# A change to a kernel

A Trainium2 kernel in Tile. Each change is traced through the code before it is run; then its result is given, and at the end why.

## The inputs

From the reference program:

~~~python
D_MODEL = 1024
BATCH = 1
SEQ = 2048
DEPTH = 2
DEC_BATCH = 1
DEC_SEQ = 512
PAST_LEN = 128
N_EVEN = (DEPTH + 1) // 2
N_ODD = DEPTH // 2
A_HEAD_DIM = 128
A_W = D_MODEL // 2
A_HEADS = A_W // A_HEAD_DIM
B_KEY_DIM = 64
B_VAL_DIM = 128
B_HEADS = (D_MODEL // 2) // B_VAL_DIM
B_K_W = B_HEADS * B_KEY_DIM
B_V_W = B_HEADS * B_VAL_DIM
GK_RANK = 16
GLA_GATE_NORM = 16.0
C_HEAD_DIM = 64
C_W = D_MODEL // 2
C_HEADS = C_W // C_HEAD_DIM
C_KV_HEADS = C_HEADS // 4
C_GROUP = C_HEADS // C_KV_HEADS
C_KV_W = C_KV_HEADS * C_HEAD_DIM
WINDOW = 128
ATT_BLOCK = 128
ROPE_THETA = 10000.0
D_HEAD_DIM = 64
D_W = D_MODEL // 2
D_HEADS = D_W // D_HEAD_DIM
W_RANK = 32
A_RANK = 32
RWKV_LN_EPS = 64e-5
CHUNK = 64
ALPHA = (2 * DEPTH) ** 0.25
BETA = (8 * DEPTH) ** -0.25
EV_SIZES = (A_W, A_W, A_W, A_W, A_W, B_K_W, B_K_W, B_V_W, GK_RANK, GK_RANK, B_V_W)
EV_IN = sum(EV_SIZES)
D_SIZES = (D_W, D_W, D_W, W_RANK, W_RANK, A_RANK, D_W)
D_SLAB = sum(D_SIZES)
OD_IN = sum(OD_SIZES)
~~~

The reference program's inputs, by name, type and shape:

~~~text
x_prompt: float32 [1, 2048, 1024]
x_sample: float32 [1, 512, 1024]
c_prompt: float32 [1, 1024]
c_sample: float32 [1, 1024]
ev_w_mod: float32 [1, 1024, 3072]
ev_b_mod: float32 [1, 3072]
ev_w_in: float32 [1, 1024, 4128]
hgrn_lb_logits: float32 [2, 2, 512]
hgrn_norm: float32 [1, 512]
gla_w_gk: float32 [1, 2, 16, 256]
gla_b_gk: float32 [1, 2, 256]
gla_norm: float32 [1, 512]
ev_w_out: float32 [1, 1024, 1024]
ev_ln_g: float32 [1, 1024]
ev_ln_b: float32 [1, 1024]
od_w_mod: float32 [1, 1024, 3072]
od_b_mod: float32 [1, 3072]
od_w_in: float32 [1, 1024, 3424]
swa_sink: float32 [1, 8]
rwkv_mix: float32 [1, 2, 2144]
rwkv_w0: float32 [1, 2, 512]
rwkv_w_w2: float32 [1, 2, 32, 512]
rwkv_a0: float32 [1, 512]
rwkv_a_w2: float32 [1, 32, 512]
rwkv_k_k: float32 [1, 512]
rwkv_k_a: float32 [1, 512]
rwkv_r_k: float32 [1, 512]
rwkv_ln_w: float32 [1, 512]
rwkv_ln_b: float32 [1, 512]
od_w_out: float32 [1, 1024, 1024]
od_ln_g: float32 [1, 1024]
od_ln_b: float32 [1, 1024]
~~~

## The kernel

This version passes the check below. Parts that the changes do not touch are left out, as marked.

~~~python
import math
from contextlib import ExitStack
import numpy as np
import concourse.bass as bass
import concourse.tile as tile
from concourse import mybir
from concourse._compat import with_exitstack
F32 = mybir.dt.float32
F32R = mybir.dt.float32r
I32 = mybir.dt.int32
BF16 = mybir.dt.bfloat16
AF = mybir.ActivationFunctionType
# ... lines 13 to 16 left out
KT = 8
NB = 512
CH = 128
# ... lines 20 to 32 left out
class Common:
    def __init__(self, ctx, tc, a, seqs):
# ... lines 35 to 39 left out
        for s, (o, n) in enumerate(seqs):
            self.blk_seq += [s] * (n // NB)
        nc = self.nc
        self.const = ctx.enter_context(tc.tile_pool(name="const", bufs=1))
        self.dram = ctx.enter_context(tc.tile_pool(name="dram", bufs=1, space=DRAM))
# ... lines 45 to 48 left out
        self.ident = self.load_const("ident", [128, 128])
        self.ones = self.const.tile([128, 128], F32, name="onesm")
        nc.vector.memset(self.ones, 1.0 / 128.0)
    def add(self, lane, gen):
        self.lanes.setdefault(lane, []).append(gen)
    def tick(self, n=1):
        for _ in range(n):
            for q in list(self.lanes.values()):
                while q:
# ... lines 58 to 62 left out
    def urgent(self, gen, offset):
        while True:
            with self.tc.high_priority(offset):
                try:
                    next(gen)
                except StopIteration:
                    return
            yield
    def drain(self, lane=None):
        while any(self.lanes.get(lane, []) if lane else [x for q in self.lanes.values() for x in q]):
# ... lines 73 to 76 left out
    def pool(self, ctx, name, bufs=1, side=None):
        return ctx.enter_context(self.tc.tile_pool(name=name, bufs=bufs, side=side, reuse_waits="tile"))
# ... lines 79 to 90 left out
    def tt(self, out, a, b, op, eng=None):
        (eng or self.nc.vector).tensor_tensor(out=out, in0=a, in1=b, op=op)
# ... lines 93 to 100 left out
    def mm(self, out, lhsT, rhs, start=True, stop=True):
        self.nc.tensor.matmul(out=out, lhsT=lhsT, rhs=rhs, start=start, stop=stop)
    def tr(self, out, in_):
        n = in_.shape[0]
        self.nc.tensor.transpose(out, in_, self.ident[0:n, 0:n])
# ... lines 106 to 114 left out
    def proj(self, w, h, ticks=1):
        hi, lo, n = w
        hh, hl = h
        ps = self.pp.tile([128, NB], F32, tag="pp", name="pp")
        for k in range(KT):
            if k in (0, 3, 6):
                self.tick(ticks)
            self.mm(ps[0:n], hi[:, k, 0:n], hh[:, k], start=(k == 0), stop=False)
            self.mm(ps[0:n], hi[:, k, 0:n], hl[:, k], start=False, stop=False)
            self.mm(ps[0:n], lo[:, k, 0:n], hh[:, k], start=False, stop=(k == KT - 1))
        return ps
    def mod_init(self):
        nc, a = self.nc, self.a
        S = len(self.seqs)
        c = self.const.tile([128, KT, S], F32, name="cT")
        nc.sync.dma_start(out=c, in_=a["cT"])
        self.cs = self.const.tile([128, KT, S], F32, name="cS")
        self.act(self.cs, c, AF.Sigmoid)
        self.tt(self.cs, c, self.cs, ALU.mult)
        self.mod = [self.const.tile([128, 24, S], F32, name=f"mod{l}") for l in range(2)]
        self.bmT = [self.load_const(f"bmodT{l}", [128, 24]) for l in range(2)]
    def mod_tiles(self, l, w, t0, nt):
        S = len(self.seqs)
        ps = self.pt.tile([128, nt, S], F32, tag="t", name="mps")
        for t in range(nt):
            for k in range(KT):
                self.mm(ps[:, t], w[:, k, t * 128:t * 128 + 128], self.cs[:, k], start=(k == 0), stop=(k == KT - 1))
        self.tt(self.mod[l][:, t0:t0 + nt], ps, self.bmT[l][:, t0:t0 + nt].unsqueeze(2).to_broadcast([128, nt, S]), ALU.add)
# ... lines 143 to 168 left out
    def gate_rows(self, l, pool):
# ... lines 170 to 172 left out
        for s in range(len(self.seqs)):
            g = pool.tile([128, 1024], F32, name=f"gt{s}")
            for hf in range(2):
                ps = self.psum()
                for j in range(4):
                    k = 4 * hf + j
                    dg = pool.tile([128, 128], F32, tag="dg", bufs=2, name="dg")
                    self.ts(dg, self.ident, self.mod[l][:, 16 + k, s:s + 1], None, ALU.mult)
                    self.mm(ps[:, j * 128:(j + 1) * 128], ones, dg)
                self.act(g[:, hf * NB:(hf + 1) * NB], ps, AF.Identity, bias=1.0)
            out.append(g)
        return out
    def out_proj(self, l, o_scr, x_src, emit_tile):
        tc, nc, a = self.tc, self.nc, self.a
        with ExitStack() as ctx:
# ... lines 188 to 205 left out
            for b in range(self.nblk):
# ... lines 207 to 211 left out
                for t in range(4):
                    tok = b * NB + t * 128
                    sl = slice(t * 128, t * 128 + 128)
# ... lines 215 to 218 left out
                    for hf in range(2):
                        cs = slice(hf * NB, hf * NB + NB)
                        ps = self.pp.tile([128, NB], F32, tag="pp", name="pp")
                        for k in range(KT):
                            if k in (0, 4):
                                self.tick()
                            self.mm(ps, oh[:, k, sl], whi[k][:, cs], start=(k == 0), stop=False)
                            self.mm(ps, oh[:, k, sl], wlo[k][:, cs], start=False, stop=False)
                            self.mm(ps, ol[:, k, sl], whi[k][:, cs], start=False, stop=(k == KT - 1))
                        self.tt(y[:, cs], ps, gt[s][:, cs], ALU.mult)
                        self.stt(y[:, cs], xt[:, cs], ALPHA, y[:, cs], ALU.mult, ALU.add)
                        nc.vector.bn_stats(st[:, hf], y[:, cs])
                    self.add("L", self.ln_tail(b, t, y, st, lng, lnb, emit_tile, (wk, sm)))
            self.drain()
    def ln_tail(self, b, t, y, st, lng, lnb, emit_tile, pools):
# ... lines 234 to 241 left out
        h = slice(0, 512)
        g = slice(512, 1024)
# ... lines 244 to 249 left out
class Even(Common):
# ... lines 251 to 258 left out
    def even_layer(self, mk_emit):
# ... lines 260 to 264 left out
        with ExitStack() as ctx:
# ... lines 266 to 269 left out
            self.rp = self.pool(ctx, "rp")
# ... lines 271 to 336 left out
        return self.wk.tile([128, n], dt, tag=tag, bufs=bufs, name=tag)
    def rt(self, tag):
        return self.rp.tile([128, NB], F32, tag=tag, bufs=5 if tag in ("qb", "dS") else 6, name=tag)
    def decay(self, lf, rows, rev, b, bc, cols, nch0):
# ... lines 341 to 350 left out
        self.tt(bc[rows].rearrange("p (c t) -> p c t", t=CH), b3,
                b3[:, :, mid:mid + 1].to_broadcast([bs.shape[0], 4, CH]), ALU.subtract)
        nc.vector.tensor_copy(cols[rows, nch0:nch0 + 4, 0], b3[:, :, mid])
        nc.vector.tensor_copy(cols[rows, nch0:nch0 + 4, 1], bc[rows].rearrange("p (c t) -> p c t", t=CH)[:, :, end])
    def silu_from(self, ps, out, tag="sg"):
# ... lines 356 to 358 left out
    def att(self, kf, qf, kb, qb):
# ... lines 360 to 362 left out
        H = 64
        pa = self.pt.tile([128, 4, 128], F32, tag="t", name="pa")
        pb = self.pt.tile([128, 4, 64], F32, tag="t", name="pb")
        for c in range(4):
# ... lines 367 to 369 left out
            A, B, W = slice(o, o + H), slice(o + H, o + CH), slice(o, o + CH)
            self.mm(pa[0:H, c], kf[:, A], qf[:, W])
            self.mm(pa[H:CH, c], kb[:, B], qb[:, W])
            self.mm(pb[0:H, c], kb[:, A], qb[:, A])
            self.mm(pb[H:CH, c], kf[:, B], qf[:, B])
        mA = self.mask_a[:].bitcast(I32).unsqueeze(1).to_broadcast([128, 4, 64])
        mB = self.mask_b[:].bitcast(I32).unsqueeze(1).to_broadcast([128, 4, 64])
# ... lines 377 to 379 left out
        nc.scalar.copy(at[0:H, :, H:CH], pa[0:H, :, H:CH])
        nc.scalar.copy(at[H:CH, :, 0:H], pa[H:CH, :, 0:H])
# ... lines 382 to 385 left out
    def tok_major(self, src, tag, eng):
        ps = self.psum()
        for c in range(4):
            self.tr(ps[:, c * CH:(c + 1) * CH], src[:, c * CH:(c + 1) * CH])
        t = self.wt(tag)
        (self.nc.scalar.copy if eng == "a" else self.nc.vector.tensor_copy)(t, ps)
        return t
    def post(self, o, col, b):
# ... lines 394 to 399 left out
        ps = self.psum()
        self.mm(ps, self.ones, sq)
        rs = self.wt("sq2")
        self.act(rs, ps, AF.Ln, bias=self.eps6)
# ... lines 404 to 418 left out
    def hgrn(self, h):
        nc, a = self.nc, self.a
        W = [self.w_tile(a["w0"], h * 640 + 128 * j, 128) for j in range(5)]
        nch = self.T // CH
        cols = [self.sm.tile([128, nch, 2], F32, tag=f"cl{d}", name=f"cl{d}") for d in range(2)]
        every = slice(0, 128)
        for s, (o0, n) in enumerate(self.seqs):
            live, state = {}, {"z": None, "done": False}
            b0, b1 = o0 // NB, (o0 + n) // NB
            for b in range(b0, b1):
# ... lines 429 to 431 left out
                E, K, Q = {}, {}, {}
# ... lines 433 to 450 left out
                nc.scalar.copy(vT, ps)
# ... lines 452 to 454 left out
                for d in range(2):
                    Q[d] = self.wt("q0", bufs=2) if d == 0 else qb
                    self.stt(Q[d], q, self.nol[:, d, h:h + 1], E[d], ALU.mult, ALU.mult)
# ... lines 458 to 461 left out
                self.add("P", self.hgrn_block(h, b, c0, K, Q, vT, oT, dSb, cols, state, b == b1 - 1))
            self.add("B", self.hgrn_back(h, b0, b1, live, cols, state))
    def hgrn_block(self, h, b, c0, K, Q, vT, oT, dSb, cols, state, last):
# ... lines 465 to 471 left out
        at = yield from self.att(K[0], Q[0], K[1], Q[1])
        for d in range(2):
            p = self.psum()
            for c in range(4):
                sl = slice(c * CH, c * CH + CH)
                self.mm(p[:, sl], kt[d][:, sl], vtok[:, sl])
            if d == 0:
                dsf = self.wt("dsf")
                nc.scalar.copy(dsf, p)
            else:
                nc.scalar.copy(dSb, p)
            yield
        po = self.po.tile([128, NB], F32, tag="o", name="po")
        for c in range(4):
            sl = slice(c * CH, c * CH + CH)
# ... lines 487 to 496 left out
            self.mm(po[:, sl], vtok[:, sl], at[:, c], start=True, stop=z is None)
            if z is not None:
                self.mm(po[:, sl], st, Q[0][:, sl], start=False, stop=True)
            state["z"] = zn
            yield
        nc.scalar.copy(oT, po)
# ... lines 503 to 505 left out
    def hgrn_back(self, h, b0, b1, live, cols, state):
        nc = self.nc
        while not state["done"]:
            yield
        z = None
        for b in reversed(range(b0, b1)):
# ... lines 512 to 514 left out
            for c in reversed(range(4)):
                cc = b * 4 + c
                sl = slice(c * CH, c * CH + CH)
                em, eg = cols[1][:, cc, 0:1], cols[1][:, cc, 1:2]
                zn = self.wk.tile([128, 128], F32, tag="zb", bufs=2, name="zb")
                if z is not None:
# ... lines 521 to 525 left out
                    self.mm(po[:, sl], st, qb[:, sl])
# ... lines 527 to 529 left out
            w = slice(0, 3 * CH) if lastb else slice(0, NB)
# ... lines 531 to 533 left out
    def gla(self, h):
# ... lines 535 to 538 left out
        W = [self.w_tile(a["w0"], base + 128 * j, 128) for j in range(3)]
        nch = self.T // CH
        cols = self.sm.tile([128, nch, 2], F32, tag="cl0", name="cl0")
        HF = (slice(0, 64), slice(64, 128))
        for s, (o0, n) in enumerate(self.seqs):
            live, state = {}, {"done": False}
            b0, b1 = o0 // NB, (o0 + n) // NB
            for b in range(b0, b1):
# ... lines 547 to 550 left out
                if h == 0:
# ... lines 552 to 554 left out
                    nc.scalar.copy(zl[64:96], zl[0:32])
# ... lines 556 to 560 left out
                nc.scalar.copy(vT, ps)
                pz = self.psum()
                self.mm(pz, self.gw[:, h * 128:h * 128 + 128], zl)
# ... lines 564 to 590 left out
    def gla_block(self, h, k, q, vT, oT, dS, state, last):
# ... lines 592 to 598 left out
        for c in range(4):
            sl = slice(c * CH, c * CH + CH)
            self.mm(p[:, sl], kt[:, sl], vtok[:, sl])
        nc.scalar.copy(dS, p)
        yield
        po = self.po.tile([128, NB], F32, tag="o", name="po")
        for c in range(4):
            sl = slice(c * CH, c * CH + CH)
            self.mm(po[:, sl], vtok[:, sl], at[:, c])
        nc.scalar.copy(oT, po)
        if last:
            state["done"] = True
        yield
    def gla_back(self, h, b0, b1, live, cols, state):
        nc = self.nc
        HF = (slice(0, 64), slice(64, 128))
        while not state["done"]:
            yield
        z = [None, None]
        for i in range(4 * (b1 - b0)):
            for d in range(2):
                rows = HF[d]
                c = 4 * b0 + i if d == 0 else 4 * b1 - 1 - i
                zn = self.wk.tile([128, 128], F32, tag=f"zg{d}", bufs=2, name="zg")
                dS = live[c // 4][2].rearrange("p (c v) -> p c v", v=CH)[rows, c % 4]
                em, eg = cols[rows, c, 0:1], cols[rows, c, 1:2]
                if z[d] is None:
                    self.ts(zn[rows], dS, eg, None, ALU.mult)
                    nc.vector.memset(dS, 0.0)
                else:
                    self.stt(zn[rows], z[d][rows], em, dS, ALU.mult, ALU.add)
                    self.ts(zn[rows], zn[rows], eg, None, ALU.mult)
                    self.act(dS, z[d][rows], AF.Copy, scale=em)
                z[d] = zn
            if i % 2:
                yield
        for b in range(b0, b1):
            oT, qd, dS = live[b]
            po = self.po.tile([128, NB], F32, tag="o", name="po")
            for c in range(4):
                sl = slice(c * CH, c * CH + CH)
                self.mm(po[:, sl], dS[:, sl], qd[:, sl])
            self.tt(oT, po, oT, ALU.add)
            yield from self.post(oT, 4 + h, b)
def odd_cols():
    out = []
    for g in range(2):
        out += list(range(256 * g, 256 * g + 256))
        out += list(range(512 + 64 * g, 512 + 64 * g + 64))
        out += list(range(640 + 64 * g, 640 + 64 * g + 64))
        out += list(range(768 + 256 * g, 768 + 256 * g + 256))
    base = 1280
    sw = list(range(64, 128)) + list(range(0, 64))
    for p in range(4):
        for off, perm in ((0, None), (512, None), (1024, sw), (1632, sw)):
            o = base + off + 128 * p
            out += [o + j for j in (perm or range(128))]
    out += list(range(base + 1536, base + 1632))
    return np.array(out)
RC = 64
# ... lines 659 to 664 stand in the diff
        nc = self.nc
        self.x1_scr = self.dram.tile([self.T, 1024], F32, name="x1_scr")
        self.h1_scr = self.dram.tile([self.nblk, 2, 128, KT, NB], F32, name="h1_scr")
        def emit(b, t, y, pools):
            wk, sm = pools
            s = self.blk_seq[b]
            tok = b * NB + t * 128
            nc.sync.dma_start(out=self.x1_scr[tok:tok + 128, :], in_=y)
            h = wk.tile([128, KT, 128], F32, tag="h1", bufs=1, name="h1")
            hh = wk.tile([128, KT, 128], F32R, tag="h1h", bufs=1, name="h1h")
            hl = wk.tile([128, KT, 128], F32R, tag="h1l", bufs=1, name="h1l")
            for hf in range(2):
                ps = self.psum()
                for j in range(4):
                    k = hf * 4 + j
                    self.tr(ps[:, j * 128:(j + 1) * 128], y[:, k * 128:(k + 1) * 128])
                for j in range(4):
                    k = hf * 4 + j
                    sc, sh = self.mod[1][:, 8 + k, s:s + 1], self.mod[1][:, k, s:s + 1]
                    if hf == 0:
                        self.act(h[:, k], ps[:, j * 128:(j + 1) * 128], AF.Identity, bias=sh, scale=sc)
                    else:
                        self.ts(h[:, k], ps[:, j * 128:(j + 1) * 128], sc, sh, ALU.mult, ALU.add)
                yield
            self.act(hh, h, AF.Copy)
            self.tt(hl, h, hh, ALU.subtract, nc.gpsimd)
            ts = slice(t * 128, t * 128 + 128)
            nc.sync.dma_start(out=self.h1_scr[b, 0, :, :, ts], in_=hh[:].bitcast(F32))
            nc.sync.dma_start(out=self.h1_scr[b, 1, :, :, ts], in_=hl[:].bitcast(F32))
            yield
        return emit
    def get_h1(self, b):
        hh = self.hp.tile([128, KT, NB], F32R, tag="hh", name="hh")
        hl = self.hp.tile([128, KT, NB], F32R, tag="hl", name="hl")
        self.nc.sync.dma_start(out=hh[:].bitcast(F32), in_=self.h1_scr[b, 0])
        self.nc.sync.dma_start(out=hl[:].bitcast(F32), in_=self.h1_scr[b, 1])
        return hh, hl
    def rwkv_consts(self):
        nc, a = self.nc, self.a
        self.mixv = self.load_const("mix", [128, 17, 2])
        self.mixc = self.const.tile([128, 17], F32, name="mixc")
        self.tt(self.mixc, self.mixv[:, :, 0], self.mixv[:, :, 1], ALU.add)
        self.ts(self.mixc, self.mixc, -1.0, 1.0, ALU.mult, ALU.add)
        self.rv = self.load_const("rvec", [128, 8, 4])
        self.omka = self.const.tile([128, 4], F32, name="omka")
        self.ts(self.omka, self.rv[:, 4], -1.0, 1.0, ALU.mult, ALU.add)
        self.bones = self.load_const("bones", [128, 128])
        self.swones = self.load_const("swones", [128, 128])
        self.tiny = self.cst("k8ln2", 8.0 * math.log(2.0))
        self.eps64 = self.cst("eps64", 64e-5)
        nb = self.nblk
        self.z_scr = self.dram.tile([4, 2, nb, 128, 8, 256], F32, name="z_scr")
        self.v_scr = self.dram.tile([4, 2, nb, 64, 8, 128], F32, name="v_scr")
# ... lines 718 to 730 left out
    def layer1_proj(self):
        tc, nc, a = self.tc, self.nc, self.a
        T = self.T
        with ExitStack() as ctx:
            mkp = lambda n, b: ctx.enter_context(tc.tile_pool(name=n, bufs=b, space=PSUM, reuse_waits="tile"))
# ... lines 736 to 741 left out
            cp = self.pool(ctx, "cp1")
            lw = cp.tile([96, 3, 512], F32R, name="lw_s")
# ... lines 744 to 751 left out
            rst = cp.tile([128, 8, 65], BF16, name="rst65")
# ... lines 753 to 756 left out
            for d in range(2):
                t = cp.tile([128, 8, 65], F32, name=f"sf{d}")
# ... lines 759 to 763 left out
            for p, al in passes:
                rj = [] if p is None else ([4] if p == 0 else []) + [1, 0, 2, 3]
                W = {}
# ... lines 767 to 771 left out
                for s, (o0, n) in enumerate(self.seqs):
                    prev = None
                    for b in range(o0 // NB, (o0 + n) // NB):
                        h = self.get_h1(b)
                        z = {}
                        while self.rows_out > 1:
                            self.tick()
                        for j in rj:
# ... lines 780 to 782 left out
                            nc.scalar.copy(t[0:m, 1:NB + 1], ps[0:m])
# ... lines 784 to 789 left out
                        if prev is not None and rj:
                            self.add("R", self.rwkv_rows(p, *prev))
                            self.rows_out += 1
                        prev = (b, z)
                        for g, j in al:
                            while len(self.lanes.get("R", [])) > 3:
# ... lines 796 to 799 left out
                            nc.scalar.copy(x, ps)
                            self.add("R", self.attn_rows(g, b, j, x))
                    if rj:
                        for j, t in prev[1].items():
                            nc.gpsimd.memset(t[:, NB + 1:NB + 2], 0.0)
                        self.add("R", self.rwkv_rows(p, *prev))
                        self.rows_out += 1
            self.drain()
    def attn_rows(self, g, b, j, x):
# ... lines 809 to 819 left out
        sw = self.tmp()
        for r in range(0, m, 32):
            o = r + 32 if r % 64 == 0 else r - 32
            nc.sync.dma_start(out=sw[o:o + 32], in_=x[r:r + 32])
# ... lines 824 to 827 left out
        if j == 2:
            vp = self.psum()
            for c in range(4):
                self.tr(vp[:, c * 128:(c + 1) * 128], x[:, c * 128:(c + 1) * 128])
            vt = self.tmp()
            v4 = vt[:, 0:256].rearrange("p (c j) -> p c j", j=64)
            nc.scalar.copy(v4, vp.rearrange("p (c j) -> p c j", j=128)[:, :, 64:128])
# ... lines 835 to 839 left out
        self.tt(sw[0:m], sw[0:m], sin[0:m], ALU.mult)
        yield
        self.tt(xc[0:m], xc[0:m], sw[0:m], ALU.add)
# ... lines 843 to 847 left out
        for i, t in enumerate((hi, lo)):
# ... lines 849 to 865 left out
        return self.wk.tile([128, n], dt, tag=tag, bufs=bufs, name=tag)
    def tmp(self):
        return self.wk.tile([128, NB], F32, tag="tmp", bufs=TMP1, name="tmp")
    def rwkv_rows(self, p, b, z):
# ... lines 870 to 872 left out
        H0, H1 = slice(0, 64), slice(64, 128)
        if p == 0:
# ... lines 875 to 883 left out
            for j in range(3):
                r = slice(32 * j, 32 * j + 32)
# ... lines 886 to 896 left out
        ps = self.psum()
        self.mm(ps, self.bones, sq)
# ... lines 899 to 904 left out
        for j in range(3):
# ... lines 906 to 908 left out
            self.mm(ps, self.lw[:, j, p * 128:p * 128 + 128], t)
# ... lines 910 to 927 left out
        nc.scalar.copy(X2[H0], km[H0])
        nc.scalar.copy(X1[H1], km[H1])
# ... lines 930 to 934 left out
        ps = self.psum()
        self.mm(ps, self.swones, t)
# ... lines 937 to 942 left out
        for d in range(2):
# ... lines 944 to 949 left out
            self.act(e1, G, AF.Exp, scale=-DEC)
            e2 = self.wk.tile([128, 8, 64], F32, tag="e2", bufs=1, name="e2")
            self.act(e2, G[:, :, 1:65], AF.Exp, scale=DEC)
            vv = v
            if d == 1:
                vv = self.tmp()
                nc.scalar.copy(vv, v[:, ::-1])
            yield
            nc.vector.tensor_copy(self.ecol[:, p, d, db * 8:db * 8 + 8], e1[:, :, 64])
            Z = self.wk.tile([128, 8, 256], F32, tag="Z", bufs=1, name="Z")
            self.tt(Z[:, :, 0:64], view(kk), e1[:, :, 0:64], ALU.mult)
            self.tt(Z[:, :, 64:128], view(r), e1[:, :, 1:65], ALU.mult, nc.gpsimd)
            self.tt(Z[:, :, 128:192], view(X1), e2, ALU.mult)
            self.tt(Z[:, :, 192:256], view(X2), e2, ALU.mult)
            nc.sync.dma_start(out=self.z_scr[p, d, db], in_=Z)
            yield
            vp = self.psum()
            for c in range(4):
                self.tr(vp[:, c * 128:(c + 1) * 128], vv[:, c * 128:(c + 1) * 128])
            vt = self.tmp()
            nc.scalar.copy(vt, vp)
            v4 = vt.rearrange("p (c j) -> p c j", j=128)
            for o in range(2):
                nc.sync.dma_start(out=self.v_scr[p, d, db, :, o::2], in_=v4[64 * o:64 * o + 64])
            yield
        self.rows_out -= 1
    def layer1_core(self):
        tc, nc, a = self.tc, self.nc, self.a
        with ExitStack() as ctx:
            cp = self.pool(ctx, "cp2")
            lp = self.pool(ctx, "lp2")
            self.wk = self.pool(ctx, "wk2", bufs=2)
            self.ap = self.pool(ctx, "ap2", bufs=2)
            mkp = lambda n, b: ctx.enter_context(tc.tile_pool(name=n, bufs=b, space=PSUM, reuse_waits="tile"))
            pg, pr, pT, pc = mkp("pg", 1), mkp("pr", 1), mkp("pT", 2), mkp("pc", 1)
            self.pa = mkp("pa", 2)
            self.pt = pr
            mk = cp.tile([128, 2, 64], F32, name="mk")
            nc.sync.dma_start(out=mk, in_=a["mk"])
            mS = mk[:, 0:1].to_broadcast([128, 4, 64])
            mI = mk[:, 1:2].to_broadcast([128, 4, 64])
            mb = cp.tile([128, 4, 16], F32, name="mkb")
            nc.sync.dma_start(out=mb, in_=a["mkb"])
            M0, M1, MO = (mb[:, i:i + 1].to_broadcast([128, 8, 16]) for i in range(3))
            ME = [mb[:, 3:4, i:i + 1].to_broadcast([128, 8, 16]) for i in range(2)]
            Q = (slice(0, 64), slice(64, 128))
            B1, B2 = (slice(0, 32), slice(64, 96)), (slice(32, 64), slice(96, 128))
            NS = 4
            every = slice(0, 128)
            def zeroed(name, shape, eng):
                t = cp.tile(shape, F32, name=name)
                eng.memset(t, 0.0)
                return t
# ... lines 1003 to 1017 stand in the diff
                    for i in range(n // NB):
# ... lines 1019 to 1107 stand in the diff
                nc.sync.dma_start(out=TC, in_=tms[n % 2][d].rearrange("c p t -> p c t"))
                yield
                small = lambda tag: lp.tile([128, 8, 32], F32, tag=tag, bufs=2, name=tag)
                te, tt, xs = small("TE"), small("TT"), small("XS")
                for i in range(2):
                    self.tt(te[:, :, 16 * i:16 * i + 16], TC, ME[i], ALU.mult)
                nc.vector.transpose(out=tt, in_=te)
                x = pT.tile([128, 8, 32], F32, tag="t", name="px")
                for c in range(8):
                    for g in range(4):
                        q = slice(32 * g, 32 * g + 32)
                        self.mm(x[q, c], LO[q, c], tt[q, c])
                nc.scalar.copy(xs, x)
                yield
                y = pT.tile([128, 8, 32], F32, tag="t", name="py")
                for c in range(8):
                    for g in range(4):
                        q = slice(32 * g, 32 * g + 32)
                        self.mm(y[q, c], xs[q, c], te[q, c])
                self.tt(te, te, y, ALU.add)
# ... lines 1128 to 1134 stand in the diff
                    for i in range(2):
                        self.mm(x[B2[i], c], OF[B1[i], c], tt[B1[i], c])
                xs = small("XS")
                nc.scalar.copy(xs[B2[0]], x[B2[0]])
                nc.vector.tensor_copy(xs[B2[1]], x[B2[1]])
                yield
                y = pT.tile([128, 8, 32], F32, tag="t", name="py")
                for c in range(8):
                    for i in range(2):
                        self.mm(y[B1[i], c], xs[B2[i], c], te[B2[i], c])
                nc.scalar.copy(tl[B1[0], :, B2[0]], y[B1[0]])
                nc.vector.tensor_copy(tl[B1[1], :, B2[1]], y[B1[1]])
                yield
                for hf in range(2):
                    GB, R, rho, sw = data.pop((n, d, hf))
                    t1 = pT.tile([128, 4, 128], F32, tag="t", name="t1")
                    for c in range(4):
                        self.mm(t1[:, c], tl[:, 4 * hf + c], R[:, c])
                    nc.scalar.copy(sw[0][Q[0]], t1[Q[0]])
                    nc.scalar.copy(sw[1][Q[1]], t1[Q[1]])
                    yield
                    RX = self.wk.tile([128, 4, 128], F32, tag=f"RX{d}", bufs=2, name="RX")
                    OH = self.wk.tile([128, 4, 128], F32, tag=f"OH{d}", bufs=2, name="OH")
                    for hd in range(2):
                        q, o = Q[hd], Q[1 - hd]
                        f = pT.tile([128, 4, 128], F32, tag="t", name="fin")
                        for c in range(4):
                            self.mm(f[:, c], sw[hd][:, c], GB[hd][:, c])
                        self.tt(RX[q, :, 0:64], f[q, :, 0:64], rho[q], ALU.add)
                        self.tt(RX[q, :, 64:128], f[q, :, 64:128],
# ... lines 1165 to 1171 stand in the diff
            rx = {}
            S0 = [None, None]
            ns = [0, 0]
            acc = set()
            acc_scr = self.dram.tile([2, self.nblk, 128, NB], F32, name="acc_scr")
            def chain(n, d):
                p, b, first = steps[n]
                if first:
                    S0[d] = None
                od = self.wk.tile([128, NB], F32, tag=f"od{d}", bufs=1, name="od")
                o4 = od.rearrange("p (c t) -> p c t", t=RC)
                if d == 1:
                    o4 = o4[:, ::-1, ::-1]
                for hf in range(2):
                    while (n, d, hf) not in rx:
                        yield
                    RX, OH = rx.pop((n, d, hf))
                    for c in range(4):
                        k = c % 2
                        if k == 0:
                            po = pc.tile([128, 4, 64], F32, tag=f"c{d}", name="chain")
                            skips = 0
                        ss = SS[d][ns[d] % 2]
                        ns[d] += 1
                        skip = S0[d] is None
                        if not skip:
                            self.mm(po[:, k:3:2 - k], S0[d], RX[:, c].rearrange("p (a b) -> p a b", b=64))
                            self.tt(ss[Q[1], Q[0]], po[Q[1], 2], OH[Q[1], c, 64:128], ALU.add)
                            self.tt(ss[Q[0], Q[1]], po[Q[0], 2], OH[Q[0], c, 64:128], ALU.add)
                        else:
                            nc.vector.tensor_copy(ss[Q[1], Q[0]], OH[Q[1], c, 64:128])
                            nc.vector.tensor_copy(ss[Q[0], Q[1]], OH[Q[0], c, 64:128])
                            nc.vector.tensor_copy(o4[:, 0], OH[:, 0, 0:64])
                            skips = 1
                        yield
                        tp = po[:, 2:4].rearrange("p a b -> p (a b)")
                        self.tr(tp, ss)
                        s0 = self.wk.tile([128, 128], F32, tag=f"S0{d}", bufs=2, name="S0")
                        gc = b * 8 + 4 * hf + c
                        self.act(s0, tp, AF.Copy, scale=self.ecol[:, p, d, gc:gc + 1])
                        S0[d] = s0
                        yield
                        if k == 1:
                            self.tt(o4[:, 4 * hf + c - 1 + skips:4 * hf + c + 1], po[:, skips:2],
                                    OH[:, c - 1 + skips:c + 1, 0:64], ALU.add)
                nb_ = b if d == 0 else self.flip(b)
                if (p, nb_) in acc:
                    acc.remove((p, nb_))
                    while len(self.lanes.get("post", [])) > 1:
                        yield
                    o1 = self.wk.tile([128, NB], F32, tag="oacc", bufs=2, name="oacc")
                    nc.sync.dma_start(out=o1, in_=acc_scr[p % 2, nb_])
                    yield
                    yield
                    self.tt(o1, od, o1, ALU.add, nc.gpsimd)
                    self.add("post", self.rwkv_post(p, nb_, o1))
                else:
                    nc.sync.dma_start(out=acc_scr[p % 2, nb_], in_=od)
                    acc.add((p, nb_))
                yield
            self.add("X", self.attention())
            for n in range(N):
# ... lines 1234 to 1241 stand in the diff
        t1 = lambda: self.wk.tile([128, NB], F32, tag="ptmp", bufs=3, name="ptmp")
        ps = self.psum()
        self.mm(ps, self.bmean, o)
        c = t1()
        self.tt(c, o, ps, ALU.subtract)
        sq = t1()
        self.act(sq, c, AF.Square)
        yield
        ps = self.psum()
        self.mm(ps, self.bmean, sq)
        self.act(sq, ps, AF.Ln, bias=self.eps64)
        self.act(sq, sq, AF.Exp, scale=-0.5)
        g = t1()
        nc.sync.dma_start(out=g, in_=self.bv_scr[p, b])
        yield
        yield
        self.tt(c, c, sq, ALU.mult)
        self.ts(c, c, self.rv[:, 6, p:p + 1], self.rv[:, 7, p:p + 1], ALU.mult, ALU.add)
        yield
        self.tt(c, c, g, ALU.add, nc.gpsimd)
        g = t1()
        nc.sync.dma_start(out=g, in_=self.g_scr[p, b])
        yield
        self.tt(c, c, g, ALU.mult, nc.gpsimd)
        yield
        self.out_split(c, 4 + p, b)
        yield
    def attention(self):
        nc, a, ap = self.nc, self.a, self.ap
        msk = ap.tile([128, 384], F32, tag="amask", bufs=1, name="amask")
        nc.sync.dma_start(out=msk, in_=a["amask"])
        snk = ap.tile([128, 8], F32, tag="sink", bufs=1, name="sink")
        nc.sync.dma_start(out=snk, in_=a["sink"])
        nsk = ap.tile([128, 8], F32, tag="nsink", bufs=1, name="nsink")
        self.ts(nsk, snk, -1.0, None, ALU.mult)
        u = 0
        for g in range(2):
            for s, (o0, n) in enumerate(self.seqs):
                for b in range(o0 // NB, (o0 + n) // NB):
                    while self.stepA < 2 * u:
                        yield
                    u += 1
                    yield from self.attend(g, b, o0, o0 + n, msk, snk, nsk)
    def attend(self, g, b, s0, s1, msk, snk, nsk):
        nc, ap = self.nc, self.ap
        w0, w1 = max(b * NB - 128, s0), min(b * NB + NB + 128, s1)
        K = ap.tile([128, 2, 768], F32R, tag="kw", bufs=1, name="kw")
        nc.sync.dma_start(out=K[:, :, 0:w1 - w0].bitcast(F32), in_=self.ak_scr[g, :, :, w0:w1])
        V = ap.tile([128, 6, 64], F32, tag="vw", bufs=1, name="vw")
        nc.sync.dma_start(out=V[:, 0:(w1 - w0) // 128], in_=self.av_scr[g, :, w0 // 128:w1 // 128])
        yield
        for qt in range(4):
# ... lines 1294 to 1296 left out
            ts = slice(qt * 128, qt * 128 + 128)
# ... lines 1298 to 1303 left out
            P = []
            yield
            for hd in range(4):
                ps = self.pa.tile([128, 384], F32, tag="s", name="score")
                for i in range(2):
                    self.mm(ps[:, 0:nk], q[:, hd], K[:, i, k0 - w0:k1 - w0], start=(i == 0), stop=(i == 1))
                sp = ap.tile([128, 384], F32, tag="sp", name="sp")
                h = 4 * g + hd
                nc.vector.tensor_tensor_reduce(sp[:, 0:nk], ps[:, 0:nk], msk[:, m0:m0 + nk], -0.125,
                                               nsk[:, h:h + 1], ALU.add, ALU.min, nm[:, hd:hd + 1])
                pr = ap.tile([128, 384], F32, tag="pr", bufs=5, name="pr")
                nc.scalar.activation(out=pr[:, 0:nk], in_=sp[:, 0:nk], func=AF.Exp, bias=nm[:, hd:hd + 1],
                                     scale=-1.0, accum_out=den[:, hd:hd + 1])
                P.append(pr)
                if hd % 2:
# ... lines 1319 to 1326 left out
            for hd in range(4):
                pr = P[hd]
                self.ts(pr[:, 0:nk], pr[:, 0:nk], rd[:, hd:hd + 1], None, ALU.mult)
                pt = self.pa.tile([128, 384], F32, tag="s", name="pt")
                for i in range(nt):
                    self.tr(pt[:, i * 128:(i + 1) * 128], pr[:, i * 128:(i + 1) * 128])
                pT = ap.tile([128, 384], F32, tag="pT", name="pT")
                nc.scalar.copy(pT[:, 0:nk], pt[:, 0:nk])
                yield
                r = slice(64 * (hd % 2), 64 * (hd % 2) + 64)
                for i in range(nt):
                    self.mm(po[r, hd // 2], V[:, (k0 - w0) // 128 + i], pT[:, i * 128:(i + 1) * 128],
# ... lines 1339 to 1345 left out
            for i, t in enumerate((yh, yl)):
# ... lines 1347 to 1362 left out
def prep(inputs, tp=2048, ts=512):
# ... lines 1364 to 1366 left out
    x = np.concatenate([g["x_prompt"][0][:tp], g["x_sample"][0][:ts]], 0)
# ... lines 1368 to 1371 left out
    r["ident"] = np.eye(128, dtype=np.float32)
# ... lines 1373 to 1394 left out
    c1 = odd_cols()
# ... lines 1396 to 1399 left out
    sw = np.concatenate([np.arange(64, 128), np.arange(64)])
    pr = lambda v: v.reshape(4, 128).T
    ps = lambda v: v.reshape(4, 128)[:, sw].T
    r["rvec"] = f(np.stack([pr(g["rwkv_w0"][0][0]), pr(g["rwkv_w0"][0][1]), pr(g["rwkv_a0"][0]), pr(g["rwkv_k_k"][0]),
                            pr(g["rwkv_k_a"][0]), pr(g["rwkv_r_k"][0]), ps(g["rwkv_ln_w"][0]),
# ... lines 1405 to 1407 left out
    hd = np.arange(128) // 64
    r["bones"] = f((hd[:, None] == hd[None]).astype(np.float32))
    r["swones"] = f((hd[:, None] != hd[None]).astype(np.float32))
# ... lines 1411 to 1424 left out
    wo = g["od_w_out"][0].copy()
    rows = np.arange(1024)
    for p in range(4):
        o = 512 + 128 * p
        rows[o:o + 128] = o + sw
# ... lines 1430 to 1445 left out
~~~

## The check

Each version is built for the chip and then run in the instruction-level simulator with its race detector on. The run must end, and the outputs must be finite and agree with the reference within bounds. A version can fail by a data race, a semaphore race, a deadlock, NaN or inf, wrong values, a read of memory that it has not written, or a refusal by the build. The simulator fills memory that was never written with NaN and refuses most reads of bytes that still belong to an earlier tile. Tile gives a tile its slot at its first write; tiles of one tag take their slots in the order in which the code first writes them, while other ready work may be reordered; a deadlock over slots is found when the kernel is built.

## Change 1, to the kernel above

~~~diff
--- before.py
+++ after.py
@@ -659,6 +659,7 @@
 TMP1 = 8
 COSB = 1
 PRI = (1000, 3000, 2000)
+INVP = False
 DEC = math.exp(-0.5)
 class Odd(Even):
     def odd_emit(self):
@@ -1003,15 +1004,11 @@
             TL = [zeroed(f"TL{d}", [128, 8, 128], nc.vector) for d in range(2)]
             SS = [[zeroed(f"SS{d}{i}", [128, 128], nc.vector) for i in range(2)] for d in range(2)]
             SW = [[[cp.tile([128, 4, 128], F32, name=f"SW{d}{i}{h}") for h in range(2)] for i in range(NS)] for d in range(2)]
-            def unit_rows(sw):
-                for h in range(2):
-                    nc.gpsimd.tensor_copy(sw[h][Q[h]], self.ident[Q[h]].unsqueeze(1).to_broadcast([64, 4, 128]))
             for i in range(NS):
                 for d in range(2):
                     for h in range(2):
                         o = Q[1 - h]
                         (nc.vector, nc.gpsimd)[h].memset(SW[d][i][h][o, :, Q[h]], 0.0)
-                        nc.scalar.copy(SW[d][i][h][Q[h]], self.ident[Q[h]].unsqueeze(1).to_broadcast([64, 4, 128]))
             steps = []
             for p in range(4):
                 for s, (o0, n) in enumerate(self.seqs):
@@ -1019,89 +1016,90 @@
                         steps.append((p, o0 // NB + i, i == 0))
             N = len(steps)
             data = {}
-            doneA, doneI = [False] * N, [False] * N
+            doneA, doneI = set(), set()
+            INV = nc.gpsimd if INVP else nc.vector
             nT = [0, 0]
             self.stepA = 0
             lms = [self.dram.tile([2, 8, 128, 16], F32, name=f"lm{i}") for i in range(2)]
             tms = [self.dram.tile([2, 8, 128, 16], F32, name=f"tm{i}") for i in range(2)]
-            def stageA(n):
+            def stageA(n, d):
                 p, b, _ = steps[n]
                 self.stepA = n
-                for d in range(2):
-                    LD = lp.tile([128, 8, 32], F32, tag="LD", bufs=2, name="LD")
-                    OF = lp.tile([128, 8, 32], F32, tag=f"OF{d}", bufs=2, name="OF")
-                    LO = lp.tile([128, 8, 32], F32, tag=f"LO{d}", bufs=2, name="LO")
-                    data[n, d] = (OF, LO)
-                    for hf in range(2):
-                        u = 2 * n + hf
-                        while nT[d] < u - NS + 1:
-                            yield
-                        cs = slice(4 * hf, 4 * hf + 4)
-                        sw = SW[d][u % NS]
-                        GB = [lp.tile([128, 4, 128], F32, tag=f"GB{d}{hd}", bufs=4, name="GB") for hd in range(2)]
-                        R = lp.tile([128, 4, 128], F32, tag=f"R{d}", bufs=4, name="R")
-                        rho = lp.tile([128, 4, 64], F32, tag=f"rho{d}", bufs=4, name="rho")
-                        data[n, d, hf] = (GB, R, rho, sw)
-                        Z = lp.tile([128, 4, 256], F32, tag="Z", bufs=2, name="Zc")
-                        nc.sync.dma_start(out=Z, in_=self.z_scr[p, d, b, :, cs])
-                        nc.sync.dma_start(out=rho, in_=self.z_scr[p, d, b, :, cs, 64:128])
-                        LR = lp.tile([128, 4, 128], F32, tag="LR", bufs=2, name="LR")
-                        for hd in range(2):
-                            o = Q[1 - hd]
-                            nc.sync.dma_start(out=LR[Q[hd], :, Q[hd]], in_=self.z_scr[p, d, b, Q[hd], cs, 0:64])
-                            nc.sync.dma_start(out=sw[hd][o, :, o], in_=self.v_scr[p, d, b, :, cs, o])
+                LD = lp.tile([128, 8, 32], F32, tag="LD", bufs=2, name="LD")
+                OF = lp.tile([128, 8, 32], F32, tag=f"OF{d}", bufs=2, name="OF")
+                LO = lp.tile([128, 8, 32], F32, tag=f"LO{d}", bufs=2, name="LO")
+                data[n, d] = (OF, LO)
+                for hf in range(2):
+                    u = 2 * n + hf
+                    while nT[d] < u - NS + 1:
+                        yield
+                    cs = slice(4 * hf, 4 * hf + 4)
+                    sw = SW[d][u % NS]
+                    GB = [lp.tile([128, 4, 128], F32, tag=f"GB{d}{hd}", bufs=4, name="GB") for hd in range(2)]
+                    R = lp.tile([128, 4, 128], F32, tag=f"R{d}", bufs=4, name="R")
+                    rho = lp.tile([128, 4, 64], F32, tag=f"rho{d}", bufs=4, name="rho")
+                    data[n, d, hf] = (GB, R, rho, sw)
+                    Z = lp.tile([128, 4, 256], F32, tag="Z", bufs=2, name="Zc")
+                    nc.sync.dma_start(out=Z, in_=self.z_scr[p, d, b, :, cs])
+                    nc.sync.dma_start(out=rho, in_=self.z_scr[p, d, b, :, cs, 64:128])
+                    MV = lp.tile([128, 4, 64], F32, tag="MV", bufs=2, name="MV")
+                    for hd in range(2):
+                        o = Q[1 - hd]
+                        nc.sync.dma_start(out=sw[hd][o, :, o], in_=self.v_scr[p, d, b, :, cs, o])
+                    for hd in range(2):
+                        q, o = Q[hd], Q[1 - hd]
+                        ps = pg.tile([128, 4, 128], F32, tag="g", name="gram")
+                        for c in range(4):
+                            self.mm(ps[:, c], Z[q, c, 128:256], Z[q, c, 0:128])
+                        for i, blk in enumerate((B1[hd], B2[hd])):
+                            nc.scalar.copy(LD[blk, cs], ps[blk, :, 32 * i:32 * i + 32])
+                        nc.scalar.copy(OF[B1[hd], cs], ps[B1[hd], :, 32:64])
+                        self.tt(GB[hd][:, :, 0:64], ps[:, :, 64:128], mI, ALU.mult)
+                        self.tt(MV[o], ps[o, :, 0:64], mS[o], ALU.mult)
+                        yield
+                    bk = pr.tile([128, 4, 128], F32, tag="t", name="bk")
+                    for c in range(4):
+                        self.tr(bk[:, c], Z[:, c, 128:256])
+                    for hd in range(2):
+                        nc.scalar.copy(GB[hd][:, :, 64:128], bk[:, :, Q[hd]])
+                    yield
+                    rp = pr.tile([128, 4, 128], F32, tag="t", name="rps")
+                    for c in range(4):
                         for hd in range(2):
                             q, o = Q[hd], Q[1 - hd]
-                            ps = pg.tile([128, 4, 128], F32, tag="g", name="gram")
-                            for c in range(4):
-                                self.mm(ps[:, c], Z[q, c, 128:256], Z[q, c, 0:128])
-                            for i, blk in enumerate((B1[hd], B2[hd])):
-                                nc.scalar.copy(LD[blk, cs], ps[blk, :, 32 * i:32 * i + 32])
-                            nc.scalar.copy(OF[B1[hd], cs], ps[B1[hd], :, 32:64])
-                            self.tt(GB[hd][:, :, 0:64], ps[:, :, 64:128], mI, ALU.mult)
-                            self.tt(LR[o, :, q], ps[o, :, 0:64], mS[o], ALU.mult)
-                            yield
-                        bk = pr.tile([128, 4, 128], F32, tag="t", name="bk")
-                        for c in range(4):
-                            self.tr(bk[:, c], Z[:, c, 128:256])
-                        for hd in range(2):
-                            nc.scalar.copy(GB[hd][:, :, 64:128], bk[:, :, Q[hd]])
-                        yield
-                        rp = pr.tile([128, 4, 128], F32, tag="t", name="rps")
-                        for c in range(4):
-                            for hd in range(2):
-                                self.mm(rp[Q[hd], c], LR[:, c, Q[hd]], sw[hd][:, c])
-                        nc.scalar.copy(R, rp)
-                        yield
-                    LC = lp.tile([128, 8, 16], F32, tag="LC", bufs=2, name="LC")
-                    L1 = lp.tile([128, 8, 16], F32, tag="L1", bufs=1, name="L1")
-                    self.tt(LC, LD[:, :, 0:16], M0, ALU.mult)
-                    self.tt(L1, LD[:, :, 16:32], M1, ALU.mult)
-                    self.tt(LC, LC, L1, ALU.add)
-                    nc.sync.dma_start(out=lms[n % 2][d].rearrange("c p t -> p c t"), in_=LC)
-                    nc.vector.memset(LO[:, :, 0:16], 0.0)
-                    self.tt(LO[:, :, 16:32], LD[:, :, 16:32], MO, ALU.mult)
-                doneA[n] = True
-            def inverse(n):
-                while not doneA[n]:
+                            self.mm(rp[q, c, q], Z[q, c, 0:64], self.ident[q, q])
+                            self.mm(rp[q, c, o], MV[o, c], sw[hd][o, c, o])
+                    nc.scalar.copy(R, rp)
                     yield
-                A = self.wk.tile([128, 16, 16], F32, tag="A", bufs=2, name="A")
-                nc.sync.dma_start(out=A, in_=lms[n % 2].rearrange("d c (g s) t -> (d c g) s t", s=16))
+                LC = lp.tile([128, 8, 16], F32, tag="LC", bufs=2, name="LC")
+                L1 = lp.tile([128, 8, 16], F32, tag="L1", bufs=1, name="L1")
+                self.tt(LC, LD[:, :, 0:16], M0, ALU.mult)
+                self.tt(L1, LD[:, :, 16:32], M1, ALU.mult)
+                self.tt(LC, LC, L1, ALU.add)
+                nc.sync.dma_start(out=lms[n % 2][d].rearrange("c p t -> p c t"), in_=LC)
+                nc.vector.memset(LO[:, :, 0:16], 0.0)
+                self.tt(LO[:, :, 16:32], LD[:, :, 16:32], MO, ALU.mult)
+                doneA.add((n, d))
+            def inverse(n, d):
+                while (n, d) not in doneA:
+                    yield
+                A = self.wk.tile([64, 16, 16], F32, tag=f"A{d}", bufs=2, name="A")
+                nc.sync.dma_start(out=A, in_=lms[n % 2][d].rearrange("c (g s) t -> (c g) s t", s=16))
                 yield
-                tp = self.wk.tile([128, 64], F32, tag="tp", bufs=1, name="tp")
+                tp = self.wk.tile([64, 64], F32, tag=f"tp{d}", bufs=1, name="tp")
                 for j in range(14, 0, -1):
                     w = 15 - j
                     t3 = tp[:, 0:j * w].rearrange("p (a b) -> p a b", b=w)
-                    self.tt(t3, A[:, 0:j, j:j + 1].to_broadcast([128, j, w]),
-                            A[:, j:j + 1, j + 1:16].to_broadcast([128, j, w]), ALU.mult)
-                    self.tt(A[:, 0:j, j + 1:16], A[:, 0:j, j + 1:16], t3, ALU.add)
+                    self.tt(t3, A[:, 0:j, j:j + 1].to_broadcast([64, j, w]),
+                            A[:, j:j + 1, j + 1:16].to_broadcast([64, j, w]), ALU.mult, INV)
+                    self.tt(A[:, 0:j, j + 1:16], A[:, 0:j, j + 1:16], t3, ALU.add, INV)
                     if j % 5 == 0:
                         yield
-                nc.vector.memset(A[:].rearrange("p a b -> p (a b)")[:, 0:256:17], 1.0)
-                nc.sync.dma_start(out=tms[n % 2].rearrange("d c (g s) t -> (d c g) s t", s=16), in_=A)
-                doneI[n] = True
+                INV.memset(A[:].rearrange("p a b -> p (a b)")[:, 0:256:17], 1.0)
+                nc.sync.dma_start(out=tms[n % 2][d].rearrange("c (g s) t -> (c g) s t", s=16), in_=A)
+                doneI.add((n, d))
             def stageT(n, d):
-                while not doneI[n]:
+                while (n, d) not in doneI:
                     yield
                 tl, (OF, LO) = TL[d], data.pop((n, d))
                 TC = lp.tile([128, 8, 16], F32, tag="TC", bufs=2, name="TC")
@@ -1128,7 +1126,7 @@
                 for i in range(2):
                     nc.vector.transpose(out=tt[B1[i]], in_=te[B1[i]])
                     nc.scalar.copy(tl[B2[i], :, B2[i]], te[B2[i]])
-                    nc.gpsimd.tensor_copy(tl[B1[i], :, B1[i]], te[B1[i]])
+                    nc.vector.tensor_copy(tl[B1[i], :, B1[i]], te[B1[i]])
                 yield
                 x = pT.tile([128, 8, 32], F32, tag="t", name="px")
                 for c in range(8):
@@ -1165,7 +1163,6 @@
                                 self.ident[q, q].unsqueeze(1).to_broadcast([64, 4, 64]), ALU.add)
                         nc.scalar.copy(OH[o], f[o])
                         if hd == 1:
-                            unit_rows(sw)
                             rx[n, d, hf] = (RX, OH)
                             nT[d] += 1
                         yield
@@ -1234,8 +1231,8 @@
                 for d in range(2):
                     self.add(f"T{d}", self.urgent(stageT(n, d), PRI[0]))
                     self.add(f"C{d}", self.urgent(chain(n, d), PRI[1]))
-                self.add("A", stageA(n))
-                self.add("I", self.urgent(inverse(n), PRI[2]))
+                    self.add(f"A{d}", stageA(n, d))
+                    self.add(f"I{d}", self.urgent(inverse(n, d), PRI[2]))
             self.drain()
     def rwkv_post(self, p, b, o):
         nc = self.nc
~~~

### Trace

1. The diff in order.
   - `INVP = False` is new.
   - `unit_rows` and the initial identity copies into `SW[d][i][h][Q[h]]` go.
   - `doneA`/`doneI` become sets, and `INV` resolves to `nc.vector`.
   - `stageA` takes `d`. `LR` [128,4,128] and its DMA go, and `MV` [128,4,64] (tag "MV", bufs 2) arrives.
   - The `rp` product changes from one K=128 matmul per (c, hd) to two K=64 matmuls into disjoint column halves of one PSUM tile.
   - `inverse` takes `d`, with `A{d}` [64,16,16], `tp{d}` [64,64] and DRAM slices `lms[n % 2][d]`, `tms[n % 2][d]`.
   - One `tl` copy moves from gpsimd to vector.
   - The lanes become A0, A1, I0 and I1.

2. Who writes `SW` rows `Q[h]` now? In stageA the only read is `sw[hd][o, c, o]`, whose bytes come from the `v_scr` DMA into `sw[hd][o, :, o]`. In stageT the read is `sw[hd][:, c]`, all 128 rows. Rows `Q[hd]` come from `nc.scalar.copy(sw[0][Q[0]], t1[Q[0]])` and its twin, every column. Rows `o` come from the `v_scr` DMA for columns `o` and from the kept memset for columns `Q[h]`. Every byte is written before its read.

3. Algebra of `rp`. Formerly, `rp[q]` was Z[q]ᵀ times identity rows plus masked Gramᵀ times sw rows `o`. Identity rows `q` are non-zero only in columns `q`, and sw[o, q] is zero. So columns `q` hold Zᵀ and columns `o` hold MVᵀ·v. The new pair writes exactly `rp[q, c, q]` and `rp[q, c, o]`. For hd = 0, 1 and c = 0..3 all four 64×64 blocks of each c are filled, so `nc.scalar.copy(R, rp)` reads no unwritten byte, and the values agree. All operands are F32 [64,64] starting at partition 0 or 64.

4. `MV` coverage: hd=0 writes rows 64:128 and hd=1 writes rows 0:64, before the rp matmuls in program order. Each multiply has one PSUM and one SBUF input, which VectorE may take.

5. Slots with two interleaved A lanes. Each lane is a queue, so at most one `LD`, one `Z` and one `MV` per lane is live in program order: two live, bufs 2. `L1` (bufs 1) is written and read with no yield between. `gram`, `bk` and `rps` are each evacuated before the following yield. A new A0 tile at step n+1 takes the place of A0's tile at n, whose readers are already emitted. No cycle forms.

6. Can A(n+2, d) overwrite `lms[n % 2][d]` before inverse(n, d) reads it? For u = 2(n+2) the guard is `nT[d] < u - NS + 1`, that is nT[d] must reach 2n+1. That count comes from stageT(n, d), which waits on `(n, d) not in doneI`, added after the inverse's read. For n=0: u=4, nT ≥ 1. For the last, n+2=19: u=38, nT ≥ 35. The same chain protects `tms`, since inverse(n+2) needs both halves of A(n+2), so nT[d] ≥ 2n+2. Closed per direction.

7. Inverse shapes: `c (g s) t -> (c g) s t` with s=16 gives 8·8 = 64 rows of 16×16, matching `A`. The largest `j*w` is 7·8 = 56 against 64 columns of `tp`. `memset` on 0:256:17 touches 16 diagonal elements. All legal.

8. `stepA` is now set by two lanes and may step back by one, which only delays attention. With 5 blocks × 2 groups the last requirement is 18, and the final value is 19. The two chains are driven alike, one tick per round, so reuse of `acc_scr[p % 2]` would need a drift of seven or more steps; nothing printed produces that.

9. PSUM for `rps`: [128,4,128] F32 is 2048 bytes per partition, one bank. For hd=0, c=0:
   - `self.mm(rp[q, c, q], Z[q, c, 0:64], self.ident[q, q])` reads SBUF rows 0:64 and writes partitions 0:64, columns 0:64.
   - `self.mm(rp[q, c, o], MV[o, c], sw[hd][o, c, o])` reads rows 64:128 and writes partitions 0:64, columns 64:128.

   The row tile follows the operands' start partition, so these are row tiles 0 and 64, both in column tile 0, in one bank and in quadrants 0 and 1. At hd=1 the pair is rows 64:128 then rows 0:64, both into partitions 64:128. The pattern repeats for c = 1, 2, 3.

10. Is there an order between the two? Both sit on TensorE and touch disjoint columns, and no wait on completion stands between them. The Trainium skill's TensorE page states that matmuls in distinct row groups run concurrently, with starts about 4 ns apart; completion in program order does not stop their writes from overlapping. The skill's PSUM page states that different row tiles must not access the same bank at the same time, that software must synchronise them, and that two such writes of one tiling mode to one bank × quadrant raise the collision error. Tile's dependency tracking gives two TensorE instructions queue order only, which does not cover row tiles. Disjoint columns do not help, since the hazard is per bank × quadrant.

11. Does a printed neighbour already carry this shape? In stageT, `self.mm(x[q, c], LO[q, c], tt[q, c])` uses four row tiles in one bank, but each writes its own quadrant. `x[B2[i], c]` and `y[B1[i], c]` likewise send two row tiles to different quadrants. The gram matmuls use one row tile per PSUM tile. The removed `LR[:, c, Q[hd]]` form was K=128, a single row tile. The same-quadrant overlap is therefore new with this change.

12. The first matmul's start flag clears bits over the bank's quadrants, but nothing accumulates in `rps`, so the sums do not suffer from that.

13. Weighing: data flow, masks, slots, DRAM reuse and lane guards hold, and the values would agree if the matmuls ran one at a time. The remaining fault is the pair of unsynchronised writes by row tiles 0 and 64 into the same bank and quadrants, met at the first `rps` tile and at every one after. The forecast is a PSUM bank conflict reported as a race; the doubt is whether the check models row tiles this finely.

Verdict before the run: it fails with a data race (chance of passing: 35 in 100).

### Result

The version deadlocked.

~~~text
DeadlockException: Deadlock detected!
Tile oacc_34693 (needed by I-34694, InstDMACopy from kernel.py::1220) is waiting for a slot of tag 'oacc' (without tag= or offset=, a tile's tag is its name) of pool 'wk2' (bufs=2); all of that tag's slots are held by oacc_33287, oacc_33469.
Tile od_34997 (needed by I-35001, InstTensorCopy from kernel.py::1201) is waiting for a slot of tag 'od0' of pool 'wk2' (bufs=1); all of that tag's slots are held by od_33506.
Tile od_35177 (needed by I-35181, InstTensorCopy from kernel.py::1201) is waiting for a slot of tag 'od1' of pool 'wk2' (bufs=1); all of that tag's slots are held by od_33670.
Tile chain_35281 (needed by I-35282, InstMatmult from kernel.py::102) is waiting for a slot of tag 'c0' of pool 'pc' (bufs=1); all of that tag's slots are held by chain_34998.
Tile chain_35458 (needed by I-35459, InstMatmult from kernel.py::102) is waiting for a slot of tag 'c1' of pool 'pc' (bufs=1); all of that tag's slots are held by chain_35178.
Tile rho_31047 (needed by I-31050, InstDMACopy from kernel.py::1044) is waiting for a slot of tag 'rho0' of pool 'lp2' (bufs=4); all of that tag's slots are held by rho_29335, rho_29608, rho_30203, rho_30465.
Tile rho_31088 (needed by I-31091, InstDMACopy from kernel.py::1044) is waiting for a slot of tag 'rho1' of pool 'lp2' (bufs=4); all of that tag's slots are held by rho_29376, rho_29633, rho_30246, rho_30492.
Tile LO_31708 (needed by I-32541, InstMemset from kernel.py::1080) is waiting for a slot of tag 'LO0' of pool 'lp2' (bufs=2); all of that tag's slots are held by LO_30021, LO_30875.
Tile LO_31743 (needed by I-32578, InstMemset from kernel.py::1080) is waiting for a slot of tag 'LO1' of pool 'lp2' (bufs=2); all of that tag's slots are held by LO_30056, LO_30909.
Tile RX_30977 (needed by I-30984, InstTensorTensor from kernel.py::92) is waiting for a slot of tag 'RX0' of pool 'wk2' (bufs=2); all of that tag's slots are held by RX_30129, RX_30337.
[cut]
~~~

## Trying a fix

In the message, which is cut, `RX_30977` waits for `RX0` slots held by `RX_30129` and `RX_30337`. `od_34997` waits behind `od_33506`, whose sum needs `oacc_34693`; that waits for `oacc_33287` and `oacc_33469`, read by `rwkv_post`. Its PSUM tile likely shares tag `t` (bufs 1) with `rps`, whose copy into `R` needs `stageT` to advance past `RX`. That closes the circle. The per-direction `stageA` lanes set it off: a step falls from 16 yields to 8, while `chain` needs at least 17 and may wait for `post`. `nT` counts halves written, so nothing holds `stageT` to two unread `RX`. The gate belongs before `data.pop`: once `chain` pops a half, all reads of the one before are emitted. `OH` has the same counts and is covered.

~~~diff
--- before.py
+++ after.py
@@ -1145,4 +1145,6 @@
                 yield
                 for hf in range(2):
+                    while any(key[1] == d for key in rx):
+                        yield
                     GB, R, rho, sw = data.pop((n, d, hf))
                     t1 = pT.tile([128, 4, 128], F32, tag="t", name="t1")
~~~

With the gate, each direction has at most one half in use by `chain` and one just written, which fits bufs=2 of `RX` and `OH`. `chain` never waits for a later half, so the generators keep moving, and `stageA` follows through `nT`. No space is added. The risks are an overrun in the cut part or in left-out lines, and the row-tile pair of steps 9 and 10, which the deadlock may have hidden. Chance of passing: 77 in 100.

The patched version failed with a data race.

~~~text
PsumBankConflict: PSUM bank conflict (core 0): PE WRITE(rps_21519) and the earlier PE WRITE(rps_21519) both use PSUM bank 1, partitions 0-31, and nothing orders them: the earlier instruction is PE instruction #10765 and engine PE is only synchronized with PE instructions through #10760. PSUM collision: two Tensor Engine matmuls from different row tiles (stationary operands at SBUF partitions 0 and 64, tiling mode 64x64) write the same PSUM bank quadrant (partitions 0-63 and 0-63) without ordering. The PE array runs different row tiles of one tiling mode concurrently; on trn2 this is NRT error 1004 (PSUM_COLLISION) at 4 or more fp32 columns per matmul and silently wrong sums at 1-2 columns. Order the two with a semaphore wait, or put them on different banks. (neuron-cc's scheduler fences such pairs, in a pass concourse does not run; Tile serializes the accesses to each PSUM bank.)
[cut]
~~~

### A second try, on top of the first

The deadlock no longer shows; the first patch let the build go on, and the fault it hid appears: the one that steps 9 and 10 found. `rps_21519`, bank 1, is written from stationary partitions 0 and 64, into partitions 0-63 both times; the earlier instruction is PE instruction #10765, and PE is only synchronized through #10760. The message is cut. The two `rp` matmuls of each `hd` bring it about. Recounted by operand rows, row tile 0 makes all of columns 0:64 (`Z` for the upper block, `MV` for the lower), and row tile 64 makes all of columns 64:128. A repair can keep these groups apart. Two PSUM tiles in turn, each copied into its half of `R`, supply a wait and need no ninth bank; the listed pools already take eight.

~~~diff
--- before.py
+++ after.py
@@ -1064,11 +1064,11 @@
                         nc.scalar.copy(GB[hd][:, :, 64:128], bk[:, :, Q[hd]])
                     yield
-                    rp = pr.tile([128, 4, 128], F32, tag="t", name="rps")
-                    for c in range(4):
-                        for hd in range(2):
-                            q, o = Q[hd], Q[1 - hd]
-                            self.mm(rp[q, c, q], Z[q, c, 0:64], self.ident[q, q])
-                            self.mm(rp[q, c, o], MV[o, c], sw[hd][o, c, o])
-                    nc.scalar.copy(R, rp)
+                    for hd in range(2):
+                        q, o = Q[hd], Q[1 - hd]
+                        rp = pr.tile([128, 4, 64], F32, tag="t", name="rps")
+                        for c in range(4):
+                            self.mm(rp[q, c], Z[q, c, 0:64], self.ident[q, q])
+                            self.mm(rp[o, c], MV[q, c], sw[1 - hd][q, c, q])
+                        nc.scalar.copy(R[:, :, q], rp)
                     yield
                 LC = lp.tile([128, 8, 16], F32, tag="LC", bufs=2, name="LC")
~~~

Each `rps` tile now takes matmuls of one row tile only, and tag `t` of `pr` has one slot, so the second tile's matmuls wait for the copy of the first. Both halves of `R` are filled with the same products. Every tile is read before the next is written, so no slot circle arises. No space is added. What remains is another conflict behind this one, in parts left out or in the cut message. Chance of passing: 84 in 100.

The patched version passed the check.

The last run confirms both patches together; the first alone failed, the second was not run alone, and the patched version was not run on a chip. It cures both faults. The gate also holds back `t1` and its copies, which need no `RX` slot. The second `rps` tile's matmuls wait for the first's copy, an overlap given up, and `R` takes two copies. The first try's `rps` link through tag `t` is a guess at the left-out `psum`.

## Why change 1 failed

With two slots, the write of half k+2 waits for the reads of half k. If that write comes first in code order, the build can still go on, because other ready work may be reordered. It stops when those reads in turn wait, through the order of other tags, for work that needs the write. The build finds such a circle, so no program exists for a chip to run. A guard that puts the write of half k+2 after the reads of half k in code order rules it out for `RX`. Before the change there was no such guard either; at 16 yields of stage A per step against 17 or 19 of `chain`, the order of the code closed no circle.

The second fault's rule is on the Trainium skill's PSUM page: different row tiles of one tiling mode must not write one bank and quadrant at the same time, and software must order them. Queue order on TensorE is not enough. The K=128 product over `LR` had a single row tile, which protected these lines before.

The trace in hindsight. No step visited `RX` or `OH`, or set the pace of T against that of the chain. Step 5 counted `LD`, `Z`, `MV` and `L1` and ended "No cycle forms", though the split into lanes lets stage A, and with it T, run faster against the chain. Step 8 said "The two chains are driven alike, one tick per round" and compared the chains only with each other. The printed yields, 11 per step of `stageT` against 17 or 19 of `chain`, with `bufs=2` on `RX` and no counter for the chain, showed the danger; the exact trip of the stop needs the tick and post lines.

Step 6's bound recounts correctly, but guards A against T alone. Step 13's "data flow, masks, slots, DRAM reuse and lane guards hold" is therefore false for the slots and the lane guards. The build stopped first, on the deadlock, so the verdict's data race was not what stopped the version. Steps 9 and 10 hold all the same: once the deadlock was gone, the check reported that pair. The patched version gives each `rps` tile one row tile.

To carry over. When a change splits a generator lane so that a stage is fed faster, count the yields per step of each producer and consumer, and check that a tile passed between lanes has a guard that keeps the producer within the tag's `bufs`, or that its reads cannot come to wait for the producer's next write. A fault found by the trace can still stand behind the one that the build reports first.
